# Pacing of the expert-row stream through the second half of the dense key loop in the work order

A Trainium2 kernel in raw Bass, reviewed for correctness before it was run.

## The reference

~~~python
import math
import jax, jax.numpy as jnp
from jax import lax
import numpy as np
D_MODEL = 1024
BATCH = 1
SEQ = 512
DEPTH = 1
CHUNK = 64
EPS = 1e-6
SSD_WIDTH = D_MODEL // 2
SSD_HEAD_DIM = 64
SSD_HEADS = SSD_WIDTH // SSD_HEAD_DIM
SSD_GROUPS = 2
SSD_HEADS_PER_GROUP = SSD_HEADS // SSD_GROUPS
SSD_STATE = 128
CONV_WIDTH = 4
SSD_CONV_CH = SSD_WIDTH + 2 * SSD_GROUPS * SSD_STATE
DIFF_WIDTH = D_MODEL - SSD_WIDTH
DIFF_HEADS = 4
DIFF_VDIM = DIFF_WIDTH // DIFF_HEADS
DIFF_QKDIM = DIFF_VDIM // 2
ROPE_DIM = DIFF_QKDIM // 4
ROPE_THETA = 500000.0
Q_BLOCK = 128
QK_COLS = DIFF_HEADS * 2 * DIFF_QKDIM
SPLITS = (SSD_WIDTH,
          SSD_WIDTH + SSD_CONV_CH,
          SSD_WIDTH + SSD_CONV_CH + SSD_HEADS,
          SSD_WIDTH + SSD_CONV_CH + SSD_HEADS + QK_COLS,
          SSD_WIDTH + SSD_CONV_CH + SSD_HEADS + 2 * QK_COLS)
IN_COLS = SPLITS[-1] + DIFF_WIDTH
MIX_WIDTH = SSD_WIDTH + DIFF_WIDTH
PEER_HEADS = 8
N_KEYS = 128
N_EXPERTS = N_KEYS * N_KEYS
PEER_KEY_DIM = 256
PEER_HALF = PEER_KEY_DIM // 2
PEER_TOPK = 16
PEER_TOKEN_BLOCK = 128
kernel_name = "hybrid_ssd_diffattn_peer_block"
def rmsnorm(x, w):
    xf = x.astype(jnp.float32)
    y = xf * lax.rsqrt(jnp.mean(xf * xf, axis=-1, keepdims=True) + EPS)
    return (y * w.astype(jnp.float32)).astype(x.dtype)
def rotary_tables(seq):
    inv = jnp.power(ROPE_THETA, -jnp.arange(0, ROPE_DIM, 2, dtype=jnp.float32) / ROPE_DIM)
    ang = jnp.arange(seq, dtype=jnp.float32)[:, None] * inv[None, :]
    return jnp.cos(ang), jnp.sin(ang)
def partial_rotary(x, cos, sin):
    half = ROPE_DIM // 2
    c = cos[:, None, None, :]
    s = sin[:, None, None, :]
    xf = x.astype(jnp.float32)
    x1, x2, xp = xf[..., :half], xf[..., half:ROPE_DIM], xf[..., ROPE_DIM:]
    out = jnp.concatenate([x1 * c - x2 * s, x1 * s + x2 * c, xp], axis=-1)
    return out.astype(x.dtype)
def causal_depthwise_conv(u, w, b):
    out = lax.conv_general_dilated(
        u, w[:, None, :].astype(u.dtype), window_strides=(1,),
        padding=[(CONV_WIDTH - 1, 0)],
        dimension_numbers=('NWC', 'WIO', 'NWC'),
        feature_group_count=u.shape[-1])
    return out + b.astype(u.dtype)
def ssd_branch(z, xbc, dt_raw, conv_w, conv_b, dt_bias, a_log, d_skip, norm_w):
    f32 = jnp.float32
    b, s, _ = z.shape
    nc = s // CHUNK
    G, HG = SSD_GROUPS, SSD_HEADS_PER_GROUP
    xbc = jax.nn.silu(causal_depthwise_conv(xbc, conv_w, conv_b))
    xs, bm, cm = jnp.split(xbc, [SSD_WIDTH, SSD_WIDTH + G * SSD_STATE], axis=-1)
    xs = xs.reshape(b, nc, CHUNK, G, HG, SSD_HEAD_DIM).astype(f32)
    bm = bm.reshape(b, nc, CHUNK, G, SSD_STATE).astype(f32)
    cm = cm.reshape(b, nc, CHUNK, G, SSD_STATE).astype(f32)
    dt = jax.nn.softplus(dt_raw.astype(f32) + dt_bias.astype(f32)).reshape(b, nc, CHUNK, G, HG)
    a = -jnp.exp(a_log.astype(f32)).reshape(G, HG)
    a_cs = jnp.cumsum(dt * a, axis=2)
    xdt = xs * dt[..., None]
    seg = a_cs[:, :, :, None] - a_cs[:, :, None, :]
    causal = jnp.tril(jnp.ones((CHUNK, CHUNK), dtype=bool))[:, :, None, None]
    decay = jnp.exp(jnp.where(causal, seg, -jnp.inf))
    cb = jnp.einsum('bclgn,bcsgn->bclsg', cm, bm)
    y_diag = jnp.einsum('bclsg,bclsgh,bcsghp->bclghp', cb, decay, xdt)
    decay_to_end = jnp.exp(a_cs[:, :, -1:] - a_cs)
    states = jnp.einsum('bclgn,bclgh,bclghp->bcghpn', bm, decay_to_end, xdt)
    chunk_decay = jnp.exp(a_cs[:, :, -1])
    def step(carry, inp):
        st, dc = inp
        return carry * dc[..., None, None] + st, carry
    init = jnp.zeros_like(states[:, 0])
    _, prev = lax.scan(step, init, (jnp.moveaxis(states, 1, 0), jnp.moveaxis(chunk_decay, 1, 0)))
    prev = jnp.moveaxis(prev, 0, 1)
    y_off = jnp.einsum('bclgn,bcghpn,bclgh->bclghp', cm, prev, jnp.exp(a_cs))
    y = y_diag + y_off + xs * d_skip.astype(f32).reshape(G, HG)[:, :, None]
    y = y.reshape(b, s, SSD_WIDTH)
    y = (y * jax.nn.silu(z.astype(f32))).reshape(b, s, G, SSD_WIDTH // G)
    y = y * lax.rsqrt(jnp.mean(y * y, axis=-1, keepdims=True) + EPS)
    y = y.reshape(b, s, SSD_WIDTH) * norm_w.astype(f32)
    return y.astype(z.dtype)
def diff_attention(q, k, v, qn_w, kn_w, lq1, lk1, lq2, lk2, subln_w, lambda_init, cos, sin):
    f32 = jnp.float32
    b, s, _ = q.shape
    nb = s // Q_BLOCK
    q = q.reshape(b, s, DIFF_HEADS, 2, DIFF_QKDIM)
    k = k.reshape(b, s, DIFF_HEADS, 2, DIFF_QKDIM)
    vf = v.reshape(b, s, DIFF_HEADS, DIFF_VDIM).astype(f32)
    q = partial_rotary(rmsnorm(q, qn_w), cos, sin).astype(f32)
    kf = partial_rotary(rmsnorm(k, kn_w), cos, sin).astype(f32)
    lam = (jnp.exp(jnp.sum(lq1.astype(f32) * lk1.astype(f32)))
           - jnp.exp(jnp.sum(lq2.astype(f32) * lk2.astype(f32))) + lambda_init)
    qb = jnp.moveaxis(q.reshape(b, nb, Q_BLOCK, DIFF_HEADS, 2, DIFF_QKDIM), 1, 0)
    k_chunk = jnp.arange(s) // CHUNK
    scale = DIFF_QKDIM ** -0.5
    def block(args):
        qi, i = args
        q_chunk = (i * Q_BLOCK + jnp.arange(Q_BLOCK)) // CHUNK
        mask = k_chunk[None, :] <= q_chunk[:, None]
        sc = jnp.einsum('bqhjd,bkhjd->bhjqk', qi, kf) * scale
        p = jax.nn.softmax(jnp.where(mask, sc, -jnp.inf), axis=-1)
        attn = p[:, :, 0] - lam * p[:, :, 1]
        return jnp.einsum('bhqk,bkhd->bqhd', attn, vf)
    o = lax.map(block, (qb, jnp.arange(nb)))
    o = jnp.moveaxis(o, 0, 1).reshape(b, s, DIFF_HEADS, DIFF_VDIM)
    o = rmsnorm(o, subln_w) * (1.0 - lambda_init)
    return o.reshape(b, s, DIFF_WIDTH).astype(v.dtype)
def peer_ffn(x, w_q, sub_keys, u, v):
    f32 = jnp.float32
    b, s, d = x.shape
    tb = PEER_TOKEN_BLOCK
    xt = x.reshape((b * s) // tb, tb, d)
    K = PEER_TOPK
    def block(xb):
        q = (xb @ w_q).reshape(tb, PEER_HEADS, 2, PEER_HALF).astype(f32)
        sc = jnp.einsum('thjd,hjnd->thjn', q, sub_keys.astype(f32))
        s_half, i_half = lax.top_k(sc, K)
        cand = (s_half[:, :, 0, :, None] + s_half[:, :, 1, None, :]).reshape(tb, PEER_HEADS, K * K)
        cand_idx = (i_half[:, :, 0, :, None] * N_KEYS + i_half[:, :, 1, None, :]).reshape(tb, PEER_HEADS, K * K)
        top_s, top_pos = lax.top_k(cand, K)
        idx = jnp.take_along_axis(cand_idx, top_pos, axis=-1)
        g = jax.nn.softmax(top_s, axis=-1)
        u_sel = u[idx]
        v_sel = v[idx]
        h = jax.nn.gelu(jnp.einsum('td,thkd->thk', xb, u_sel).astype(f32), approximate=False)
        return jnp.einsum('thk,thkd->td', (g * h).astype(xb.dtype), v_sel)
    out = lax.map(block, xt)
    return out.reshape(b, s, d).astype(x.dtype)
def setup_inputs(seed: int = 0) -> dict:
    key = jax.random.key(seed)
    ks = jax.random.split(key, 24)
    f32 = jnp.float32
    nrm = lambda k, shape, sc: jax.random.normal(k, shape, f32) * sc
    L = DEPTH
    dt0 = jnp.exp(jax.random.uniform(ks[5], (L, SSD_HEADS), f32) * (math.log(0.1) - math.log(0.001)) + math.log(0.001))
    return {
        'x': nrm(ks[0], (BATCH, SEQ, D_MODEL), 1.0),
        'mix_norm_w': 1.0 + nrm(ks[1], (L, D_MODEL), 0.05),
        'w_in': nrm(ks[2], (L, D_MODEL, IN_COLS), D_MODEL ** -0.5),
        'conv_w': nrm(ks[3], (L, CONV_WIDTH, SSD_CONV_CH), CONV_WIDTH ** -0.5),
        'conv_b': nrm(ks[4], (L, SSD_CONV_CH), 0.02),
        'dt_bias': dt0 + jnp.log(-jnp.expm1(-dt0)),
        'a_log': jnp.log(jax.random.uniform(ks[6], (L, SSD_HEADS), f32, 1.0, 16.0)),
        'd_skip': 1.0 + nrm(ks[7], (L, SSD_HEADS), 0.1),
        'ssd_norm_w': 1.0 + nrm(ks[8], (L, SSD_WIDTH), 0.05),
        'q_norm_w': 1.0 + nrm(ks[9], (L, DIFF_QKDIM), 0.05),
        'k_norm_w': 1.0 + nrm(ks[10], (L, DIFF_QKDIM), 0.05),
        'lambda_q1': nrm(ks[11], (L, DIFF_QKDIM), 0.1),
        'lambda_k1': nrm(ks[12], (L, DIFF_QKDIM), 0.1),
        'lambda_q2': nrm(ks[13], (L, DIFF_QKDIM), 0.1),
        'lambda_k2': nrm(ks[14], (L, DIFF_QKDIM), 0.1),
        'subln_w': 1.0 + nrm(ks[15], (L, DIFF_VDIM), 0.05),
        'w_out': nrm(ks[16], (L, MIX_WIDTH, D_MODEL), MIX_WIDTH ** -0.5),
        'ffn_norm_w': 1.0 + nrm(ks[17], (L, D_MODEL), 0.05),
        'peer_w_q': nrm(ks[18], (L, D_MODEL, PEER_HEADS * PEER_KEY_DIM), D_MODEL ** -0.5),
        'peer_sub_keys': nrm(ks[19], (L, PEER_HEADS, 2, N_KEYS, PEER_HALF), PEER_HALF ** -0.5),
        'peer_u': nrm(ks[20], (L, N_EXPERTS, D_MODEL), D_MODEL ** -0.5),
        'peer_v': nrm(ks[21], (L, N_EXPERTS, D_MODEL), 0.5),
    }
def reference(x, mix_norm_w, w_in, conv_w, conv_b, dt_bias, a_log, d_skip, ssd_norm_w,
              q_norm_w, k_norm_w, lambda_q1, lambda_k1, lambda_q2, lambda_k2, subln_w,
              w_out, ffn_norm_w, peer_w_q, peer_sub_keys, peer_u, peer_v):
    cos, sin = rotary_tables(x.shape[1])
    for layer in range(DEPTH):
        lambda_init = 0.8 - 0.6 * math.exp(-0.3 * layer)
        hn = rmsnorm(x, mix_norm_w[layer])
        proj = hn @ w_in[layer]
        z, xbc, dt_raw, q, k, v = jnp.split(proj, SPLITS, axis=-1)
        y_ssd = ssd_branch(z, xbc, dt_raw, conv_w[layer], conv_b[layer], dt_bias[layer],
                           a_log[layer], d_skip[layer], ssd_norm_w[layer])
        y_diff = diff_attention(q, k, v, q_norm_w[layer], k_norm_w[layer], lambda_q1[layer],
                                lambda_k1[layer], lambda_q2[layer], lambda_k2[layer],
                                subln_w[layer], lambda_init, cos, sin)
        x = x + jnp.concatenate([y_ssd, y_diff], axis=-1) @ w_out[layer]
        x = x + peer_ffn(rmsnorm(x, ffn_norm_w[layer]), peer_w_q[layer], peer_sub_keys[layer],
                         peer_u[layer], peer_v[layer])
    return x
_drawn_inputs = setup_inputs
def setup_inputs(seed=0):
    import zlib
    import numpy as np
    out = dict(_drawn_inputs(seed))
    spreads = {}
    factors = {}
    for name, (base, spread) in spreads.items():
        noise = np.random.default_rng([zlib.crc32(name.encode()), seed]).standard_normal(out[name].shape)
        drawn = base * np.exp(spread * noise) if base else spread * noise
        out[name] = __import__('jax').numpy.asarray(drawn.astype(out[name].dtype))
    for name, factor in factors.items():
        out[name] = (out[name] * factor).astype(out[name].dtype)
    return out
~~~

## The kernel before

This version passed the check below.

Parts that the change does not touch are left out, as marked.

~~~python
import math
import numpy as np
import concourse.bass as bass
from concourse import mybir
from contextlib import ExitStack
F32 = mybir.dt.float32
I32 = mybir.dt.int32
U32 = mybir.dt.uint32
BF16 = mybir.dt.bfloat16
ALU = mybir.AluOpType
ACT = mybir.ActivationFunctionType
AXX = mybir.AxisListType.X
P = 128
SEQ, DM = 512, 1024
NB = SEQ // P
KC = DM // P
HALF = 512
SSDW, HD, NH, NG, NST = 512, 64, 8, 2, 128
HPG = NH // NG
STRIP = 32
CONVW, CONVC = 4, 1024
CB = CONVC // P
DH, QKD, VD = 4, 64, 128
RD = 8
EPS = 1e-6
LAMBDA_INIT = 0.8 - 0.6 * math.exp(-0.3 * 0)
PH, TOPK, NKEY, NEXP = 8, 16, 128, 128 * 128
NSLOT = PH * TOPK
NEG = -3.0e38
NHALFW = 4
RING = 5
LAG = 44
MORE = 8
HB = NB // 2
HT = HB * P
UNIT = 2 * TOPK
NUNIT = HB * NSLOT // UNIT
NTOK = 4
NGRP = HT // NTOK
FIRSTJ = 64
EXTRA = P // PH
FEW = HT - EXTRA
FEWG = FEW // NTOK
LATE = 5
WARM = 12
ACT_FROM = 0, 0
COL_Z, COL_XBC, COL_DT, COL_Q, COL_K, COL_V = 0, 512, 1536, 1544, 2056, 2568
IN_TILES = (COL_XBC, COL_XBC + 512, COL_Z, COL_Q, COL_K, COL_V)
R_DTB, R_ALOG, R_D, R_QN, R_KN, R_L = 0, 8, 16, 24, 88, 152
NROW = R_L + 4 * 64
C_ID, C_IOTA, C_TRI, C_COS, C_SIN = 0, 128, 256, 384, 384 + NB * RD
NCONST = C_SIN + NB * RD
V_MIX, V_SSD, V_SUB, V_CW, V_CB = 0, 8, 12, 13, 13 + CB * CONVW
V_FIRST = V_CB + CB
V_FFN = V_FIRST + TOPK
V_SUM = V_FFN + KC
V_HEAD = V_SUM + NH
V_TOKEN = V_HEAD + PH
NCOLP = V_TOKEN + EXTRA
COVER = (0, 2, 16), (2, 4, 8), (4, 8, 4), (8, 16, 2)
NCAND = sum((end - first) * n for first, end, n in COVER)
FIRST_OF = [sum((min(a, end) - first) * n for first, end, n in COVER if first < a) for a in range(TOPK)]
def bc(ap, axis, n):
    a = ap.unsqueeze(axis)
    shape = list(a.shape)
    shape[axis] = n
    return a.broadcast_to(shape)
def row_stream():
    s = []
    for q in range(LATE * UNIT + LAG):
        n, k = q // UNIT, q % UNIT
        if n < LATE:
            s.append(("ru", q))
        if 0 < n <= LATE and k == LAG - UNIT - 4:
            s += [("e", n - 1), ("hg", n - 1)]
        if 0 < n <= LATE and k == LAG - UNIT:
            s.append(("w", n - 1))
        if q >= LAG:
            s.append(("rv", q - LAG))
        if n < LATE and k == UNIT - 1:
            s.append(("H", n))
    for n in range(LATE, NUNIT):
        s += [("ru", n * UNIT + k) for k in range(UNIT)] + [("e", n), ("H", n), ("hg", n), ("w", n)]
        s += [("rv", n * UNIT + k) for k in range(UNIT)]
    return s
def work_order():
    on = lambda names, b: [(n, b) for n in names.split()]
    many = lambda name, first, end: [(name, i) for i in range(first, end)]
    stream = row_stream()
    place = [0]
    def rows(m):
        out = []
        while place[0] < len(stream) and (m or stream[place[0]][0] not in ("ru", "rv")):
            item = stream[place[0]]
            m -= item[0] in ("ru", "rv")
            out.append(item)
            place[0] += 1
        return out
    extra_left = many("eu", 0, EXTRA)
    def extra(m):
        out = extra_left[:m]
        del extra_left[:m]
        return out
    o = many("x", 0, 4) + on("dt", 0) + many("x", 4, 5) + on("dt", 1) + many("cv", 0, 1) + many("x", 5, 6)
    o += many("cv", 1, 2) + many("x", 6, 7) + many("cv", 2, 4) + many("x", 7, 8) + on("acs", 0) + many("cv", 4, 8) + on("hl ea", 0)
    o += on("z", 0) + on("z", 1) + on("D S1 M", 0) + on("q", 0) + on("q", 1) + on("S2", 0) + on("k", 0) + on("S3", 0) + on("D", 1)
    o += on("S1 M", 1) + on("qs q1", 0) + on("k", 1) + on("S2", 1) + on("q2", 0) + on("ks k1", 0) + on("v", 0) + on("S3", 1)
    o += on("k2", 0) + on("v", 1) + many("qt", 0, 4)
    def attention(first, end, after, between):
        out = on("A", first) + on("A", first + 1) + between[:1] + on("c", first) + between[1:]
        for i in range(first, end):
            ended = [0] if i == DH else []
            out += on("B", i)
            for b in ended:
                out += on("N", b)
            if i + 2 < end:
                out += on("A", i + 2)
            if i + 1 < end:
                out += on("c", i + 1)
            for b in ended:
                out += on("n2", b)
            then = after.get(i, [])
            ahead = ended or i == 6
            out += then[:1] + on("C", i) if ahead else on("C", i)
            if (i + 1) % DH == 0:
                out += on("nq", i // DH)
            out += then[1:] if ahead else then
        return out
    def second_attention(first, end, after, between):
        out = on("m A", first) + on("m A", first + 1) + on("E", first) + between[:1] + on("c", first) + between[1:]
        for i in range(first, end):
            out += on("B", i)
            if first < i + 1 < end - 1:
                out += on("E", i + 1)
            if i + 1 < end:
                out += on("c", i + 1)
            if i + 2 < end:
                out += on("m A", i + 2)
            then = after.get(i, [])
            if i == 13:
                out += then[:1] + on("E", 15) + on("N", 2) + then[1:2] + on("n2", 2) + on("C", i) + then[2:]
            elif i > 13:
                out += then[:1] + on("C", i)
                out += on("nq", i // DH) if i == 15 else []
                out += then[1:]
            else:
                out += on("C", i)
                out += on("nq", i // DH) if i == 11 else []
                out += then
        return out
    after = {i: many("x", 9 + i, min(10 + i, 16)) for i in range(8)}
    after[4] += on("T", 0)
    after[7] += on("N n2", 1) + on("R0", 0) + on("T", 1) + many("cv", 8, 10) + on("R1 Q", 0) + many("cv", 10, 12)
    after[7] += on("R0", 1) + many("cv", 12, 14) + on("F", 0) + on("R1 Q", 1) + on("U", 0) + on("F", 1) + on("k", 2)
    after[7] += on("U", 1) + on("k", 3)
    o += attention(0, 8, after, on("x", 8))
    def pick(n):
        b, q = n // 4, n % 4
        h = b * PH + 2 * q
        return many("r", h, h + 2) + on("t", h) + on("y yc", n)
    o += many("cv", 14, 16) + many("W", 0, 4) + many("K", 0, 2) + on("ks k1", 1) + many("W", 4, 8) + many("K", 2, 4)
    o += pick(0) + on("z", 2) + on("D", 2) + on("k2", 1) + on("S1", 2) + on("z", 3) + many("qt", 4, 6) + rows(3) + on("M", 2) + rows(6)
    o += on("q", 2) + on("S2", 2) + on("q", 3) + on("S3", 2) + on("D", 3) + rows(4) + on("S1", 3) + rows(2) + on("M", 3) + on("qs q1", 1) + rows(1)
    o += on("v", 2) + on("q2", 1) + on("v", 3) + rows(2) + on("S2", 3) + many("qt", 6, 8) + on("S3", 3) + rows(1)
    at_start = many("W", 8, 9) + rows(2)
    first, second, sums, keys, columns = pick(1)
    between = {9: [first], 10: [second, sums], 11: [keys], 12: [columns] + rows(1)}
    after = {}
    for i in range(8, 16):
        after[i] = many("W", i + 1, min(i + 2, 16)) + (between[i] if i in between else rows({8: 3, 13: 1, 14: 3, 15: 0}[i]))
    after[15] = on("T", 2)
    after[15] += rows(2) + on("N n2", 3) + rows(2) + on("R0", 2) + on("T", 3) + rows(4) + on("R0", 3) + rows(5) + on("R1 Q", 2)
    after[15] += rows(4) + on("F", 2) + rows(1) + on("R1 Q", 3) + many("K", 4, 6) + on("F", 3) + on("U", 2) + many("K", 6, 8) + on("U", 3) + many("kc", 6, 8) + rows(7)
    o += second_attention(8, 16, after, at_start)
    o += many("W", 16, 20) + many("K", 8, 10) + pick(2) + rows(7) + many("W", 20, 24) + many("K", 10, 12)
    o += rows(12) + many("W", 24, 28) + many("K", 12, 14) + pick(3) + rows(9) + many("W", 28, 32) + on("gl", 0) + many("K", 14, 16)
    def cost(item):
        kind, n = item
        if kind == "yc":
            return 4.5 if n >= NUNIT else 2.5
        if kind == "y":
            return 2.5 if n >= NUNIT else 1.9
        return {"r": 3.0, "t": 3.2, "ru": 1.22, "rv": 1.25, "H": 0.2, "xi": 0.5, "w": 0.6, "ws": 1.0, "oh": 1.0}.get(kind, 0.0)
    work = []
    for n in (9, 11, 13, 15):
        h = 4 * (n // 2)
        for q, item in enumerate(many("r", h, h + 4)):
            work += [item] + rows(3)
            if (n, q) == (13, 1):
                work += on("ws", 2)
        work += on("t", h) + rows(2) + on("t", h + 2) + rows(2)
        work += on("y", n) + rows(2) + on("yc", n) + rows(1)
        if n in (11, 15):
            work += on("e", n)
    first, second, sums, keys, columns = pick(4)
    work += on("xi", 0) + rows(1) + [first] + on("xi", 1) + on("sel", 0) + rows(9) + on("oh", 0) + [second] + rows(3) + on("oh", 1) + [sums, keys, columns]
    work += rows(1) + on("ws", 3)
    spent, w = 0.0, 0
    for j in range(FIRSTJ):
        o += on("gl", j) if j else []
        o += on("ye", (j - 4) // 2) if j in (4, 6) else []
        while w < len(work) and spent < 3.36 * (j + 1):
            o.append(work[w])
            spent += cost(work[w])
            w += 1
    o += work[w:]
    o += on("ye", 2)
    g = 0
    for k, j in enumerate(range(FIRSTJ, NKEY)):
        if 0 < g < NGRP - 1:
            o += on("oh", g + 1)
        o += rows(1)
        if k >= 3:
            o += [("gm", n) for n in range(max(0, g - 3), g) if ("gm", n) not in o]
        o += on("gl", j) + on("og", g)
        o += on("eh", 2) if k == 57 else []
        g += 1
        if k == 2:
            o += on("sel", 1)
        o += on("gw", j - 1)
        o += rows(1 + (k % 4 == 0) - (k % 6 == 5))
        o += extra(1) if k % 3 == 0 and k >= 3 else []
        if k in (52, 54):
            o += on("eh", (k - 52) // 2)
    o += on("gm", NGRP - 1) + on("gw", NKEY - 1)
    first, second, sums, keys, columns = pick(LATE)
    o += rows(2) + [first] + rows(2) + [second] + rows(1) + [sums] + rows(1) + [keys] + rows(1) + [columns]
    for n in range(LATE + 1, NUNIT):
        first, second, sums, keys, columns = pick(n)
        o += rows(14) + [first] + rows(14) + [second] + rows(6) + [sums] + rows(6) + [keys] + rows(6) + [columns] + rows(18)
    o += rows(NSLOT * 2 * HB) + many("fin", 0, 2)
    return o
def block_program(nc, x, x_t, w_in, w_dt, w_out, w_q, keys_t, u, u_t, v, rows, ffn_w, cols, consts, out, away, x_kept):
    ctx = ExitStack()
    with ctx:
        def sb(name, shape, dt=F32):
            return ctx.enter_context(nc.sbuf_tensor(name, shape, dt))
        def sem(name):
            return ctx.enter_context(nc.semaphore(name))
        X = sb("X", [P, NB, DM])
        Y = sb("Y", [P, NB, DM])
        T8 = sb("T8", [P, 2, KC, HT])
        BIG = sb("BIG", [P, NKEY * HT])
        place = [0]
        first_of = {}
        def part(n, name=None):
            if name:
                first_of[name] = place[0]
            place[0] += n
            return BIG[:, place[0] - n:place[0]]
        W = part(NHALFW * 4 * HALF).rearrange("p (a n) -> p a n", a=NHALFW)
        XBC = part(CB * (HT + CONVW - 1), "XBC").rearrange("p (c n) -> p c n", c=CB)
        ROWS = part(NROW)
        ONES = part(P)
        TRIC = part(NCONST - 2 * P)
        Q2F = part(2 * PH * HT)
        Q2 = Q2F.rearrange("p (a n) -> p a n", n=HT)
        XC = Q2F[:, 0:CB * HT].rearrange("p (c n) -> p c n", c=CB)
        Z = Q2F[:, CB * HT:CB * HT + 2 * HALF].rearrange("p (b n) -> p b n", b=2)
        Q = Q2F[:, CB * HT + 2 * HALF:].rearrange("p (b n) -> p b n", b=2)
        K = part(2 * HALF, "K").rearrange("p (b n) -> p b n", b=2)
        QT = part(DH * HT, "QT").rearrange("p (h n) -> p h n", h=DH)
        DABF = part(DM)
        DAB = DABF.rearrange("p (h n) -> p h n", n=P)
        FW = DABF
        SEGF = part(DM, "SEG")
        SEG = SEGF.rearrange("p (g n) -> p g n", g=NG)
        AT = SEGF[:, 0:SEQ]
        DTT = SEGF[:, 0:SEQ]
        PPF = part(4 * HALF, "PP")
        PP = PPF.rearrange("p (a j n) -> p a j n", a=2, j=2)
        XS, XDT, XDTE = PPF[:, 0:SSDW], PPF[:, SSDW:2 * SSDW], PPF[:, 2 * SSDW:3 * SSDW]
        BM = PPF[:, 3 * SSDW:3 * SSDW + NG * NST]
        CBM = PPF[:, 3 * SSDW + NG * NST:].rearrange("p (g n) -> p g n", g=NG)
        ST = part(SSDW, "ST")
        TMP = part(2 * HALF).rearrange("p (a n) -> p a n", a=2)
        FREEJ = -(-place[0] // HT)
        place[0] = FREEJ * HT
        SCA0 = part(4 * HALF).rearrange("p (a n) -> p a n", a=4)
        V = part(NB * HALF, "V").rearrange("p (b n) -> p b n", b=NB)
        KT = part(DH * SEQ).rearrange("p (h n) -> p h n", h=DH)
        SCA1 = part(4 * HALF).rearrange("p (a n) -> p a n", a=4)
        SC = [SCA0, SCA1, V, KT]
        SCR = BIG[:, place[0]:]
        SCRJ = place[0] // HT
        HBUF = BIG[:, :].rearrange("p (j t) -> p j t", t=HT)
        ISELS = SCR[:, 1152:1664].rearrange("p (b j k) -> p b j k", b=HB, j=2)
        CONST = sb("CONST", [P, 2 * P])
        COLS = sb("COLS", [P, NCOLP])
        IDENT = CONST[:, C_ID:C_ID + P]
        IOTA = CONST[:, C_IOTA:C_IOTA + NKEY]
        TRI = TRIC[:, 0:P]
        COS, SIN = TRIC[:, P:P + NB * RD], TRIC[:, P + NB * RD:P + 2 * NB * RD]
        SS = sb("SS", [P, 8 * NB])
        DT = sb("DT", [P, NB, NH])
        DTS = sb("DTS", [P, 6, NB * NH])
        DA = sb("DA", [P, NB, NH])
        ACS = sb("ACS", [P, NB, 2 * NH])
        EACS = sb("EACS", [P, NB, NH])
        DTE = sb("DTE", [P, NB, NH])
        CD = sb("CD", [P, NB, NH])
        AH = sb("AH", [P, NH])
        OF_HEAD, OF_TOKEN = COLS[:, V_HEAD:V_HEAD + PH], COLS[:, V_TOKEN:V_TOKEN + EXTRA]
        EIDX = DA[:, :, :].rearrange("p b h -> p (b h)")[:, 0:TOPK].bitcast(I32)
        EIDXF = CD[:, :, :].rearrange("p b h -> p (b h)")[:, 0:TOPK]
        EH = DT[:, :, :].rearrange("p b h -> p (b h)")[:, 0:TOPK]
        EHM = DTS[:, 0:4, :].rearrange("p m n -> p (m n)").rearrange("p (h k) -> p h k", k=TOPK)
        EHT = ACS[:, :, :].rearrange("p b n -> p (b n)")[:, 0:EXTRA]
        UV = sb("UV", [P, RING, DM])
        SMALL = sb("SMALL", [P, 64])
        MX = sb("MX", [P, 2, 2])
        NMX = sb("NMX", [P, 2, 2])
        SUMS = sb("SUMS", [P, DH * NB, 2])
        RS = sb("RS", [P, 3, DH])
        NSQ = sb("NSQ", [P, NB, NG + DH])
        LAM = sb("LAM", [P, 6])
        LT = TMP[:, 0, 0:QKD]
        DIAG = TMP[:, 0, 0:2 * P].rearrange("p (b n) -> p b n", n=P)
        XW = Y[:, 0:2, :].rearrange("p b (c n) -> p (b c) n", n=HT)
        NORM0 = TMP[:, 1, 0:HT]
        SQT = Q2F[:, 0:KC * HT].rearrange("p (c n) -> p c n", n=HT)
        WC = sb("WC", [P, 8])
        G = sb("G", [P, NB, NSLOT])
        IDX = sb("IDX", [P, HB, NSLOT], I32)
        H = sb("H", [P, 2, UNIT])
        HG = sb("HG", [P, 2, UNIT])
        KT3 = sb("KT3", [P, 4, HT])
        EALL, EOWN, ETOK = KT3[:, 0, P:2 * P], KT3[:, 1, P:2 * P], KT3[:, 2, P:2 * P]
        SQ = KT3[:, :, :].rearrange("p (b a) n -> p b (a n)", b=2)
        SC_BACK = T8[:, 1].rearrange("p c n -> p (c n)").rearrange("p (a n) -> p a n", a=4)
        def pick_space(kind):
            nh = 4 if kind == 2 else 2
            m, place = (KT3[:, :, :].rearrange("p a n -> p (a n)") if kind == 1 else SCR[:, 0:1152]), [0]
            def part(n):
                place[0] += n
                return m[:, place[0] - n:place[0]]
            table = KT3[:, :, :].rearrange("p a n -> p (a n)") if kind == 2 else part(HALF)
            cand = table[:, HALF - nh * NCAND:HALF] if kind == 1 else part(nh * NCAND)
            return (table.bitcast(BF16), cand.rearrange("p (h c) -> p h c", c=NCAND),
                    part(2 * nh * TOPK).rearrange("p (h j k) -> p h j k", j=2, k=TOPK),
                    part(64 * (kind < 2)).rearrange("p (j k) -> p j k", j=2),
                    part(nh * TOPK).rearrange("p (h k) -> p h k", k=TOPK),
                    part(nh * TOPK).bitcast(U32).rearrange("p (h k) -> p h k", k=TOPK),
                    part(2 * nh * TOPK).bitcast(U32).rearrange("p (h m) -> p h m", m=2 * TOPK),
                    part(5 * nh * TOPK).bitcast(U32).rearrange("p (j k) -> p j k", j=5),
                    part(nh * TOPK).bitcast(BF16).rearrange("p (h m) -> p h m", m=2 * TOPK))
        KEYS_A = Q2F[:, 0:PH * NKEY].rearrange("p (a n) -> p a n", n=NKEY)
        KEYS = Y[:, HB:NB, :].rearrange("p b (a n) -> p (b a) n", n=NKEY)
        ONEHOT = X[:, HB:NB, :].rearrange("p q (a i k) -> p q a i k", a=2, i=NTOK)
        STREAM = [T8[:, 0, 0:4, :].rearrange("p c n -> p (c n)"), T8[:, 0, 4:8, :].rearrange("p c n -> p (c n)"),
                  Y[:, HB, :], Y[:, HB + 1, :]]
        NS = len(STREAM)
        def u_place(j):
            return X[:, j, :] if j in (2, 3) else STREAM[j % NS]
        BANKS = ctx.enter_context(nc.psum_tensor("BANKS", [P, 8, HALF], F32))
        PS = [BANKS[:, i, :] for i in range(8)]
        EY = HBUF[:, 0:FIRSTJ, FEW:HT]
        ld_x = [sem(f"ld_x{i}") for i in range(NB)]
        xw_done, sq_v, f_act = sem("xw_done"), sem("sq_v"), sem("f_act")
        ld_cols, diag_ready, scale_full = sem("ld_cols"), sem("diag_ready"), sem("scale_full")
        ld_t_lower, ld_t_upper, ld_t_second, w_first = (sem(n) for n in ("ld_t_lower", "ld_t_upper", "ld_t_second", "w_first"))
        ld_id, ld_par, ld_fw, ld_keys, ones_set = (sem(n) for n in ("ld_id", "ld_par", "ld_fw", "ld_keys", "ones_set"))
        w_full = [sem(f"w_full{i}") for i in range(NHALFW)]
        sq_done, rs_half, rs_done, y_ready, t_full, t_done = (sem(n) for n in (
            "sq_done", "rs_half", "rs_done", "y_ready", "t_full", "t_done"))
        proj_full, proj_free, fill_full, fill_done, conv_done, xc_done, halo_done = (sem(n) for n in (
            "proj_full", "proj_free", "fill_full", "fill_done", "conv_done", "xc_done", "halo_done"))
        dt_step, dt_act, da_ready = sem("dt_step"), sem("dt_act"), sem("da_ready")
        dab_ready, ssd_in, ssd_in_free, seg_full, seg_ready, seg_exp = (sem(n) for n in (
            "dab_ready", "ssd_in", "ssd_in_free", "seg_full", "seg_ready", "seg_exp"))
        m_ready, xdt_ready, y_full, yoff_full, st_full, y_free, st_ready, y_sq = (sem(n) for n in (
            "m_ready", "xdt_ready", "y_full", "yoff_full", "st_full", "y_free", "st_ready", "y_sq"))
        qk_ready, qk_sq = sem("qk_ready"), sem("qk_sq")
        ut_full, ut_done = sem("ut_full"), sem("ut_done")
        sc_full, mx_ready, exp_done, at_ready, att_full, att_done, pv_full, o_sq = (sem(n) for n in (
            "sc_full", "mx_ready", "exp_done", "at_ready", "att_full", "att_done", "pv_full", "o_sq"))
        yrs_half, yrs_done = sem("yrs_half"), sem("yrs_done")
        res_full, res_free = sem("res_full"), sem("res_free")
        q2_full, q2_done, ks_full, ks_done = (sem(n) for n in ("q2_full", "q2_done", "ks_full", "ks_done"))
        chosen, g_raw, g_exp, idx_ready = (sem(n) for n in ("chosen", "g_raw", "g_exp", "idx_ready"))
        ld_upper = sem("ld_upper")
        t_late, dense_keys, n_half, f_half = sem("t_late"), sem("dense_keys"), sem("n_half"), sem("f_half")
        used, h_ready, gelu_done = sem("used"), sem("h_ready"), sem("gelu_done")
        row_in = [sem(f"row_in{i}") for i in range(RING + MORE)]
        sel_ready, selt_full, selt_done = sem("sel_ready"), sem("selt_full"), sem("selt_done")
        oh_i, oh_abs, oh_ja, gb_full, gm_done, gc_done, gw_done = (sem(n) for n in (
            "oh_i", "oh_abs", "oh_ja", "gb_full", "gm_done", "gc_done", "gw_done"))
        u_in, v_in = [sem(f"u_in{i}") for i in range(NS)], [sem(f"v_in{i}") for i in range(NS)]
        hd_full, ge_done, vd_full, acc_full = sem("hd_full"), sem("ge_done"), sem("vd_full"), sem("acc_full")
        out_ready, stored, sc_away, sc_back = (sem(n) for n in ("out_ready", "stored", "sc_away", "sc_back"))
        x_away, x_back, masked = sem("x_away"), sem("x_back"), sem("masked")
        xi_in, xi_full, ex_ready, ye_full = (sem(n) for n in ("xi_in", "xi_full", "ex_ready", "ye_full"))
        ey_in, ey_out = sem("ey_in"), sem("ey_out")
        eh_gelu, eh_in, eh_full, eh_done = (sem(n) for n in ("eh_gelu", "eh_in", "eh_full", "eh_done"))
        dve_seq, lam_step, lam_act = sem("dve_seq"), sem("lam_step"), sem("lam_act")
        ORDER = work_order()
        nth = lambda names: {s: i for i, s in enumerate(s for s in ORDER if s[0] in names)}
        JOB = {s: n for s, n in nth(("x", "dt", "acs", "z", "q", "k", "v", "qt")).items()}
        fills = [s for s in JOB if s[0] == "x" and s[1] >= CB]
        JOB = {s: n for n, s in enumerate(s for s in JOB if s not in fills)}
        NORMS, TURNS, ROOTS = nth(("N", "F")), nth(("T",)), nth(("q1", "k1", "N"))
        SQUARES, RES = nth(("qs", "ks")), nth(("R0", "R1"))
        ROWSEQ = nth(("ru", "rv", "eu"))
        KW, JS, done = {}, {}, [0, 0]
        for step, i in ORDER:
            if step == "gl":
                KW[i] = min(NTOK * done[1], FEW)
                done[0] += 1
            elif step == "gm":
                JS[i] = done[0]
                done[1] += 1
        WEIGHED = {j: n for n, j in enumerate(j for j in range(NKEY) if KW[j])}
        COPIED = {g: n for n, g in enumerate(g for g in range(NGRP) if JS[g] < NKEY)}
        kind_of = lambda n: 2 if n >= NUNIT else int(n >= LATE)
        CHOSEN = nth(("r",))
        EXPS = nth(("e",))
        DENSE = {t: m for m, t in enumerate(t for t in ORDER if t[0] == "y" and t[1] >= NUNIT)}
        RAW = {n: m for m, n in enumerate(n for step, n in ORDER if step == "y" and ("e", n) in EXPS)}
        EH_NEXT = next(i for step, i in ORDER[ORDER.index(("eh", 2)):] if step == "og")
        POS = {s: i for i, s in enumerate(ORDER)}
        rows_until = lambda step: sum(s[0] in ("ru", "rv", "eu") for s in ORDER[:POS[step]])
        FIRST_V = rows_until(("gm", NGRP - 1))
# ... lines 423 to 438 left out
        SPACES = spaces()
        LAST_IN = {}
# ... lines 441 to 462 left out
        PLACES = ring_places()
        CLOSED = {}
# ... lines 465 to 498 left out
        WDT = K[:, 0, 0:KC * STRIP]
# ... lines 500 to 1209 left out
        def _(dve):
# ... lines 1211 to 1388 left out
            def choose(b, h):
                n = b * (PH // 2) + h // 2
                _, _, TOPV, _, TOPS, _, TOPI, _, _ = pick_space(kind_of(n))
# ... lines 1392 to 1398 left out
            def choose_sums(b, h):
                n = b * (PH // 2) + h // 2
                _, CAND, TOPV, _, TOPS, POS, _, _, _ = pick_space(kind_of(n))
# ... lines 1402 to 1411 left out
            def choice_space(n):
                b, q = n // 4, n % 4
                TABLE, _, _, ISELU, TOPS, POS, TOPI, PAB, VAL = pick_space(kind_of(n))
# ... lines 1415 to 1637 left out
        def _(pool):
            ROWS_IN_ORDER = list(ROWSEQ)
# ... lines 1640 to 1656 left out
def kernel(**inputs):
# ... lines 1658 to 1663 left out
    cols = np.concatenate([
# ... lines 1665 to 1667 left out
        vec("ffn_norm_w").reshape(KC, P).T, np.tile(np.eye(STRIP, NH, dtype=np.float32), (P // STRIP, 1)),
        np.tile(np.eye(PH, dtype=np.float32), (EXTRA, 1)), np.repeat(np.eye(EXTRA, dtype=np.float32), PH, axis=0)], axis=1)
# ... lines 1670 to 1692 left out
    args = [nc.dram_tensor(k, a.shape, F32, kind="ExternalInput").ap() for k, a in arrays.items()]
    args.append(nc.dram_tensor("out", (SEQ, DM), F32, kind="ExternalOutput").ap())
    args += [nc.dram_tensor(k, (P, n * HALF), F32, kind="Internal").ap() for k, n in (("away", 3), ("x_kept", 4))]
# ... lines 1696 to 1699 left out
~~~

## The change

The change evens out how many gathered expert rows are handled in each trip of the loop over keys `FIRSTJ` to `NKEY`. Each trip takes one row before the `gl`/`og` pair and one or two after `gw`, and the trips that skipped their second row no longer do so. Ten more rows are handled under the matmuls of the dense phase, which shortens the tail of rows left after it.

~~~diff
--- before.py
+++ after.py
@@ -217,9 +217,9 @@
         g += 1
         if k == 2:
             o += on("sel", 1)
         o += on("gw", j - 1)
-        o += rows(1 + (k % 4 == 0) - (k % 6 == 5))
+        o += rows(1 + (k % 4 == 0))
         o += extra(1) if k % 3 == 0 and k >= 3 else []
         if k in (52, 54):
             o += on("eh", (k - 52) // 2)
     o += on("gm", NGRP - 1) + on("gw", NKEY - 1)
~~~

## The check

The check is the build for the chip, then a run in the instruction-level simulator with its race detector on. The run must end, and the outputs must be finite and agree with the reference within bounds. The ways it can end:

A. it passes
B. a data race: two accesses to the same memory (SBUF, PSUM or DRAM) that nothing orders, a PSUM bank conflict among them
C. a semaphore race: a wait that different increments can meet, or an increment or clear that is not ordered with a wait and can change what the wait sees
D. deadlock or hang: instructions wait on each other for ever, whether the build finds the cycle, the simulator stops, or the run times out
E. NaN or inf turns up in an output or on the way
F. wrong values: finite, but they differ from the reference by more than the check allows
G. a read of memory that was never written or still holds another tile's data, or an access out of bounds
H. the build refuses the kernel: no space, an operand or instruction that the hardware rules do not allow, or a check of the builder such as low-precision accumulation
I. the chip stops the program with an error

## The review, before the run

Only `work_order()` changes. Tables such as `ROWSEQ`, `KW`, `JS`, `POS` and `FIRST_V` are derived from `ORDER`, so they follow the new order. The main risk is that the position of a `rows(...)` call also decides which stream item lands before which `pick` item.

**Where the stream needs a new unit.** `row_stream()` emits `ru` 0..159 and `rv` 0..159 for the first `LATE = 5` units, which is 320 rows. The first 44 are `ru` alone. `ru` and `rv` then alternate up to row 276, and 44 `rv` close the part. Row number 320, counting from zero, is `("ru", 160)`, the first row of unit 5. Its expert indices are made by `pick(5)`, whose last item is `("yc", 5)`. `rows(m)` has no guard for this; it takes the next item whatever it is.

**Rows taken before the loop.**
- The first picks take 9 + 7 + 3 = 19.
- `at_start` takes 2, the `between[12]` entry 1, and the `after` entries 3 + 1 + 3 + 0. The total is 29.
- The two `after[15]` blocks take 13 and 12, giving 54.
- `rows(7)`, `rows(12)` and `rows(9)` give 82.
- The `work` list takes 19 for each of four units, giving 158, then 1 + 9 + 3 + 1, giving 172.

**The loop, 64 trips.**
- Before: 64 + 64 + 16 − 10 = 134, so 306 rows are gone at its end.
- After: 64 + 64 + 16 = 144, so 316 are gone.

**After the loop.** The line is `o += rows(2) + [first] + rows(2) + [second] + rows(1) + [sums] + rows(1) + [keys] + rows(1) + [columns]`.
- Before: 313 rows at `columns`, a margin of 7 below 320.
- After: 318 at `first` and 320 at `second`. The next three single rows are `ru` 160, 161 and 162. They precede `sums`, `keys` and `columns` of unit 5 respectively, so all three precede `("yc", 5)`.

**What the engines do with that order.** `cost` prices `ru` at 1.22 µs. That matches the Trainium skill's "VectorE: DVE Perf Modes" page for a 1024-element fp32 two-tensor pass, (1024 + 151)/0.96 ns. The row products and the choice steps `r`, `t`, `y`, `yc` therefore appear to share the Vector queue in `ORDER`. The pool block walks `ROWS_IN_ORDER = list(ROWSEQ)` to issue the gathers, and `idx_ready` is evidently its gate on `IDX`.

Vector reaches `("ru", 160)` and waits on that row's `row_in`. Pool has not issued the gather, because it waits for unit 5's `idx_ready`. That increment belongs to `("yc", 5)`, which stands behind the waiting `ru` in Vector's own queue. The cycle is closed, and a deeper ring does not help.

**Other places checked.**
- Units 1 to 4 start at rows 32, 84, 148 and 212, each after its own pick. The change touches only rows from 172 onward, and `columns` of unit 4 is already done there.
- Units 6 and 7 start at rows 384 and 448. Their `columns` would come at 369 and 433, so only unit 5 is too early.
- `extra(1)` keeps its own list. The loop has 21 chances for 16 items, unchanged.
- `e`, `hg` and `w` of unit 4 follow rows 284 and 288. They move from about k = 52..55 to about k = 49..51, ahead of `eh` 0. Their inputs from `pick(4)` are long done, and the semaphores `gelu_done` and `eh_gelu` are separate.
- `FIRST_V` grows by ten and the ring places are recomputed by `ring_places()`, whose body is not shown. A race there is possible but secondary.
- Numerics and shapes are untouched; the same rows are summed.

The least trusted place is the post-loop line interleaving `rows` with `pick(LATE)`. The remaining doubt is in the omitted code. An assertion on the order could refuse the build, or a gather without a proper wait could read an unwritten `IDX`.

A 3%, B 2%, C 1%, D 86%, E 0.5%, F 1%, G 2%, H 4%, I 0.5%

Forecast: D

## The result

The version deadlocked.

~~~text
DeadlockException: Deadlock detected!
simulate(): machine quiescent with 28 timeline(s) still parked — deadlock:
  core 0 I-11686: parked on SemWait { wait: SyncWait { sync_type: semaphore, id: 176, ant_name: Some("idx_ready"), wait_mode: sem_ge_imm, wait_value: Some(6), wait_reg: None }, receive_overhead_ns: 8 }
  core 0 I-12472: parked on SemWait { wait: SyncWait { sync_type: semaphore, id: 97, ant_name: Some("barrier_Pool_Activation_PE_DVE_SP_release"), wait_mode: sem_ge_imm, wait_value: Some(1), wait_reg: None }, receive_overhead_ns: 12 }
  core 0 I-12521: parked on DeviceAcquire { device: Engine { engine: Activation, component: WAIT_STAGE }, role: OTHER, parts: DeviceParts { mask: 65535, mode: 0 } }
  core 0 I-12522: parked on DeviceAcquire { device: Engine { engine: Activation, component: WAIT_STAGE }, role: OTHER, parts: DeviceParts { mask: 65535, mode: 0 } }
  core 0 I-12523: parked on DeviceAcquire { device: Engine { engine: Activation, component: WAIT_STAGE }, role: OTHER, parts: DeviceParts { mask: 65535, mode: 0 } }
  core 0 I-12524: parked on DeviceAcquire { device: Engine { engine: Activation, component: WAIT_STAGE }, role: OTHER, parts: DeviceParts { mask: 65535, mode: 0 } }
  core 0 I-12525: parked on DeviceAcquire { device: Engine { engine: Activation, component: WAIT_STAGE }, role: OTHER, parts: DeviceParts { mask: 65535, mode: 0 } }
  core 0 I-6619: parked on SemWait { wait: SyncWait { sync_type: semaphore, id: 174, ant_name: Some("g_raw"), wait_mode: sem_ge_imm, wait_value: Some(8), wait_reg: None }, receive_overhead_ns: 8 }
  core 0 I-6621: parked on DeviceAcquire { device: Engine { engine: Activation, component: WAIT_STAGE }, role: OTHER, parts: DeviceParts { mask: 65535, mode: 0 } }
  core 0 I-6623: parked on DeviceAcquire { device: Engine { engine: Activation, component: WAIT_STAGE }, role: OTHER, parts: DeviceParts { mask: 65535, mode: 0 } }
  core 0 I-6625: parked on DeviceAcquire { device: Engine { engine: Activation, component: WAIT_STAGE }, role: OTHER, parts: DeviceParts { mask: 65535, mode: 0 } }
  core 0 I-670: parked on SemWait { wait: SyncWait { sync_type: semaphore, id: 182, ant_name: Some("used"), wait_mode: sem_ge_imm, wait_value: Some(528), wait_reg: None }, receive_overhead_ns: 0 }
  core 0 I-9625: parked on SemWait { wait: SyncWait { sync_type: semaphore, id: 188, ant_name: Some("row_in3"), wait_mode: sem_ge_imm, wait_value: Some(768), wait_reg: None }, receive_overhead_ns: 7 }
  core 0 I-9627: parked on DeviceAcquire { devi
~~~

## The repair

A later version passed the same check. Against the failing version:

~~~diff
--- before.py
+++ after.py
@@ -188,19 +188,19 @@
             work += [item] + rows(3)
             if (n, q) == (13, 1):
                 work += on("ws", 2)
         work += on("t", h) + rows(2) + on("t", h + 2) + rows(2)
         work += on("y", n) + rows(2) + on("yc", n) + rows(1)
         if n in (11, 15):
             work += on("e", n)
     first, second, sums, keys, columns = pick(4)
     work += on("xi", 0) + rows(1) + [first] + on("xi", 1) + on("sel", 0) + rows(9) + on("oh", 0) + [second] + rows(3) + on("oh", 1) + [sums, keys, columns]
-    work += rows(1) + on("ws", 3)
+    work += rows(5) + on("ws", 3)
     spent, w = 0.0, 0
     for j in range(FIRSTJ):
         o += on("gl", j) if j else []
         o += on("ye", (j - 4) // 2) if j in (4, 6) else []
         while w < len(work) and spent < 3.36 * (j + 1):
             o.append(work[w])
             spent += cost(work[w])
             w += 1
     o += work[w:]
@@ -212,19 +212,19 @@
         o += rows(1)
         if k >= 3:
             o += [("gm", n) for n in range(max(0, g - 3), g) if ("gm", n) not in o]
         o += on("gl", j) + on("og", g)
         o += on("eh", 2) if k == 57 else []
         g += 1
         if k == 2:
             o += on("sel", 1)
         o += on("gw", j - 1)
-        o += rows(1 + (k % 4 == 0))
+        o += rows(1 + (k % 4 == 0) - (k % 6 == 5))
         o += extra(1) if k % 3 == 0 and k >= 3 else []
         if k in (52, 54):
             o += on("eh", (k - 52) // 2)
     o += on("gm", NGRP - 1) + on("gw", NKEY - 1)
     first, second, sums, keys, columns = pick(LATE)
     o += rows(2) + [first] + rows(2) + [second] + rows(1) + [sums] + rows(1) + [keys] + rows(1) + [columns]
     for n in range(LATE + 1, NUNIT):
         first, second, sums, keys, columns = pick(n)
         o += rows(14) + [first] + rows(14) + [second] + rows(6) + [sums] + rows(6) + [keys] + rows(6) + [columns] + rows(18)
~~~

## Which parts matter

Each of these was run through the same check:

- only the part of the repair at lines 197 to 197 (from `work += rows(1) + on("ws", 3)`) of the failing version: deadlocked, as before
- only the part of the repair at lines 221 to 221 (from `o += rows(1 + (k % 4 == 0))`) of the failing version: passed the check

## Why

The changed line is `o += rows(1 + (k % 4 == 0))`. Dropping `- (k % 6 == 5)` removes ten skips from the 64 trips (k = 5, 11, ..., 59). The loop therefore takes 144 stream rows instead of 134. The lines that then misbehave come after the loop and were not edited.

`row_stream()` gives 160 `ru` and 160 `rv` for the first `LATE` units, so stream row 320, counted from zero, is `("ru", 160)`. It is the first row of unit 5. Its indices come from `pick(5)`, which is `r` 10, `r` 11, `t` 10, `y` 5, `yc` 5. `rows(m)` takes whatever comes next and checks nothing.

172 rows are taken before the loop. 306 were gone after it in the passing version; 316 are gone in this one. The line `o += rows(2) + [first] + rows(2) + [second] + rows(1) + [sums] + rows(1) + [keys] + rows(1) + [columns]` then gives this order:

- `rv` 156 and 157, `r` 10
- `rv` 158 and 159, `r` 11
- `ru` 160, `t` 10
- `ru` 161, `y` 5
- `ru` 162, `yc` 5

The waiter, `ru` 160, stands before its own supplier, `yc` 5, in the one order that the Vector engine follows. Vector waits at `ru` 160 for the gathered row. Pool walks `ROWS_IN_ORDER` and holds the gather back until unit 5's indices are ready. Those come from `yc` 5, which is behind Vector's wait.

The message agrees.

- `idx_ready` is awaited at 6, which fits five finished units plus unit 5 at one increment each.
- `g_raw` is awaited at 8. The `y` steps that have an `e` run in the order 0, 1, 2, 3, 11, 15, 4, 5, so the eighth is `y` 5. Vector therefore stopped before it.
- `row_in3` is awaited at 768, which is 48 row fills of 16 each.
- `used` is awaited at 528. That is 8 × 32 × 2 = 512 rows plus 16 extra, the total for the kernel, so this waiter needs every row to be used.

The other entries shown in full (a barrier release and Activation's `WAIT_STAGE`) read as followers of these; the message is cut off before all 28 are listed.

The part at line 221, which puts `- (k % 6 == 5)` back, is the cure. Run alone, it passed. Vector again has `yc` 5 at 313 rows, seven short of 320, so the cycle is gone rather than hidden.

The part at line 197, `rows(1)` to `rows(5)`, has no share in the cure. Run alone, it deadlocked as before. It takes four more rows earlier, so 320 are gone at the loop's end and `ru` 160 comes even before `first`. With both parts, 310 rows are gone at the loop's end and `yc` 5 comes at 317. That version passed, and its margin is three rows instead of seven.

The evidence does not settle which row the 48th fill of slot 3 is, because `ring_places()` is left out. The engine of each semaphore wait is not printed either. The division between Vector and Pool rests on the code's structure and on the fit of the counts.

## On a chip

It would hang on a chip too, because it is a true cycle of semaphore waits between in-order engines and not an objection of the checker alone. The Trainium skill's "Debugging Trainium Hangs" page lists an unsatisfiable set of semaphore waits as a cause of hangs; a chip run was not made.

## The review in hindsight

The review was right. The step that decided it was counting rows through every `rows(...)` call and then reading the unchanged line after the loop: "The next three single rows are `ru` 160, 161 and 162. They precede `sums`, `keys` and `columns` of unit 5 respectively". From there it placed `ru` 160 ahead of `("yc", 5)` in Vector's own order, and the gather behind `idx_ready`.

The tool's `idx_ready` wait of 6 and `g_raw` wait of 8 match that account. Its margin of 7 for the earlier version is a count that no run measures; the run of the line 221 part alone, which restores that version, passed, as a positive margin requires.

Pool's gate on `idx_ready` lies in code that is left out, and the review marked it with "evidently"; the message shows a wait on `idx_ready` that fits, without naming the engine. No real flaw stands out.

## What to carry to other kernels

When a kernel's program order is assembled by helpers that take the next N items of a shared stream, changing one count can move later items past the fixed steps around them. Recount to the first item of each unit, and check that its producer stands earlier in the consuming engine's own order. Look at the unchanged lines after the edit, and state the margin in items: here seven rows were spare and the edit spent ten. A check in the order builder that each unit's first row follows its index step would catch this before simulation (not run).
